# Two-layer network with state-space mixing, attention and gated feed-forward

A Trainium2 kernel in raw Bass, and a series of changes to it. Each change is traced through the code, then its result is given.

SP streams weight slabs from `wstream` into two slots of `raw`; ACT copies each slab into `whi`, DVE puts the remainder into `wlo`, and PE sums three products per block into a PSUM bank. ACT and DVE empty the banks, apply tanh, exp and the gates, and write the high and low halves that feed the next stage. gpsimd issues the remaining loads and moves the state-space blocks through `scr_u`, `scr_y` and `toep`. PE, ACT, DVE and gpsimd loop over L = 2 layers, and SP over the slabs of both. Semaphores whose wait values grow with the layer and trip index order the engines, several of them given starting counts by DVE memsets of `tiny`, and `dve.drain()` separates dependent Vector operations.

## The inputs

The reference program's inputs, by name, type and shape:

~~~text
x: float32 [1, 512, 1024]
positions: int32 [1, 512]
w_in: float32 [2, 1024, 5400]
ssm_a_re: float32 [2, 32, 64]
ssm_a_im: float32 [2, 32, 64]
ssm_log_dt: float32 [2, 32]
ssm_b_re: float32 [2, 32, 64, 16]
ssm_b_im: float32 [2, 32, 64, 16]
ssm_c_re: float32 [2, 32, 16, 64]
ssm_c_im: float32 [2, 32, 16, 64]
ssm_d: float32 [2, 512]
ssm_w_glu: float32 [2, 512, 1024]
pool_w: float32 [2, 4, 128, 128]
pool_scale: float32 [2, 512]
cmp_pos: float32 [2, 2, 32, 64]
cmp_w1: float32 [2, 2, 2048, 256]
cmp_b1: float32 [2, 2, 256]
cmp_w2: float32 [2, 2, 256, 64]
w_branch: float32 [2, 3, 512, 1024]
w_out: float32 [2, 1024, 1024]
ln_g: float32 [2, 2, 1024]
ln_b: float32 [2, 2, 1024]
ffn_w_in: float32 [2, 1024, 5632]
ffn_w_out: float32 [2, 2816, 1024]
~~~

## The kernel

This version passes the check below. Parts that the changes do not touch are left out, as marked.

~~~python
import math
from contextlib import ExitStack
import numpy as np
import concourse.bass as bass
from concourse import mybir
D, S, L, P = 1024, 512, 2, 128
KD = D // P
FF = 2816
KF = FF // P
HD, CH, NCMP, CSTR = 64, 256, 31, 16
SG, SC, SN = 32, 16, 64
TAP, NCH = 8, S // 8
GP = SG // 2
ALPHA = (2 * L) ** 0.25
EPS = 1e-5
NEG = -1e30
SCALE = HD ** -0.5
GELU_A, GELU_B = 0.044715, math.sqrt(2.0 / math.pi)
MAGIC = 12582912.0
TWO_PI_1 = 6.28125
TWO_PI_2 = 0.00193500518798828125
TWO_PI_3 = 2 * math.pi - TWO_PI_1 - TWO_PI_2
PI_F = 3.1415925
# ... lines 24 to 28 left out
OGL = OB2 + 4 * NB2
OC = OGL + NGL
OO = OC + 2 * NC
OF = OO + NO
OG = OF + NF
NSLAB = OG + NG
ACT_OUTS = OGL
DGL, DC, DO, DF = 0, 8, 40, 48
DG = DF + 44
DVE_OUTS = DG + 8
SM = {}
# ... lines 40 to 45 left out
NSM = _at
CN = {}
# ... lines 48 to 51 left out
NCN = _at
def build_program(nc, wstream, w1s, smalls, norms, consts, xin, pos, out):
    f32, f32r, i32 = mybir.dt.float32, mybir.dt.float32r, mybir.dt.int32
    ACT = mybir.ActivationFunctionType
    ALU = mybir.AluOpType
    AX = mybir.AxisListType
    ds = bass.ds
    ADD, SUB, MUL, MAX, MIN = ALU.add, ALU.subtract, ALU.mult, ALU.max, ALU.min
    scr_u = nc.dram_tensor("scratch_u", (P, SC // 2 * NCH), f32).ap()
    scr_y = nc.dram_tensor("scratch_y", (P, SC // 2 * NCH), f32).ap()
    base = -(-nc.sbuf_base // 32) * 32
    used = {}
    def place(name, at, shape, dt=f32):
        n = 1
        for d in shape[1:]:
            n *= d
        used[name] = (at, at + n)
        return nc.alloc_sbuf_tensor_at(name, shape, dt, offset=base + 4 * at)
    top = [0]
    def own(name, shape, dt=f32):
        n = 1
        for d in shape[1:]:
            n *= d
        n = -(-n // 8) * 8
        t = place(name, top[0], shape, dt)
        top[0] += n
        return t
# ... lines 79 to 81 left out
    xl = own("xl", [P, KD, S], f32r)
    raw = own("raw", [P, 2, 1024])
    whi = own("whi", [P, 2, 1024], f32r)
    wlo = own("wlo", [P, 2, 1024], f32r)
    big_at = top[0]
    top[0] += 2 * KF * S
    hh = place("hh", big_at, [P, KF, S], f32r)
    hl = place("hl", big_at + KF * S, [P, KF, S], f32r)
    gates = place("gates", big_at, [P, 16, S])
    r1 = place("r1", big_at, [P, KD, S])
# ... lines 92 to 99 left out
    ys_at = top[0]
    ysh = own("ysh", [P, 4, S], f32r)
    ysl = own("ysl", [P, 4, S], f32r)
    mgh = place("mgh", ys_at, [P, KD, S], f32r)
    mgl = place("mgl", xf_at, [P, KD, S], f32r)
    cos_t = own("cos_t", [P, S])
    sin_t = own("sin_t", [P, S])
    kv_at = top[0]
    kro = own("kro", [P, 2, S])
    vtok = own("vtok", [P, 2, 4, P])
    toep = own("toep", [P, 8, P])
    sm = own("sm", [P, NSM])
    nrm = own("nrm", [P, L, 32])
    cn = own("cn", [P, NCN])
    kct = own("kct", [P, NCMP])
    vct = own("vct", [32, 2, HD])
    gq = own("gq", [P, 4, 24])
    tiny = own("tiny", [P, 64])
    carry = own("carry", [1, 8])
    pa = place("pa", big_at + 8192, [P, 10, S])
    at = big_at + 8192 + 10 * S
    def more(name, shape):
        nonlocal at
        t = place(name, at, shape)
        at += -(-int(np.prod(shape[1:])) // 8) * 8
        return t
# ... lines 126 to 189 left out
    with ctx:
        ps = ctx.enter_context(nc.psum_tensor("ps", [P, 8, S], f32))
        def sem(name):
            return ctx.enter_context(nc.semaphore(name))
# ... lines 194 to 218 left out
        pool_ready, mix_psum, mix_hi, mix_ready = sem("pool_ready"), sem("mix_psum"), sem("mix_hi"), sem("mix_ready")
        glu_tanh, glu_raw, glu_hi, glu_ready = sem("glu_tanh"), sem("glu_raw"), sem("glu_hi"), sem("glu_ready")
        mg_tanh, mg_raw, mg_hi, mg_ready = sem("mg_tanh"), sem("mg_raw"), sem("mg_hi"), sem("mg_ready")
        r_ready, rt_psum, stats_done, var_ready, sd_ready, ln_bc, ln_psum, ln_norm, ln_x = (
            sem(n) for n in ("r_ready", "rt_psum", "stats_done", "var_ready", "sd_ready", "ln_bc", "ln_psum", "ln_norm", "ln_x"))
        ff_tanh, ff_raw, ff_hi, ff_ready = sem("ff_tanh"), sem("ff_raw"), sem("ff_hi"), sem("ff_ready")
        r_kept, out_done = sem("r_kept"), sem("out_done")
        block = ctx.enter_context(nc.Block())
        def smv(name, *shape):
            a, b = SM[name]
            v = sm[:, a:b]
            if len(shape) == 2:
                v = v.rearrange("p (a b) -> p a b", a=shape[0])
            return v
        def cnv(name):
            a, b = CN[name]
            return cn[:, a:b]
        def bc(ap, axis, n):
            v = ap.unsqueeze(axis)
            shape = list(v.shape)
            shape[axis] = n
            return v.to_broadcast(shape)
        @block.sync
        def _(sp):
            with sp.Fori(0, L * NSLAB // 2) as h:
                for s in range(2):
                    sp.wait_ge(lo_ready, h * 2 + (s + 1))
                    sp.dma_start(raw[:, s, :], wstream[ds(h * 2 + s, 1), :, :].rearrange("a p n -> p (a n)"))\
                        .then_inc(raw_loaded[s], 16)
            sp.wait_ge(lo_ready, L * NSLAB + 1)
            sp.dma_start(raw[:, 0, :], wstream[L * NSLAB - 1, :, :]).then_inc(raw_loaded[0], 16)
            sp.wait_ge(x_ready, 4 + 8 * L)
            sp.dma_start(out, xf[:, :, :]).then_inc(out_done, 16)
            sp.wait_ge(out_done, 16)
        @block.gpsimd
        def _(pool):
            def wait(signal, value):
                pool.drain()
                pool.wait_ge(signal, value)
                pool.tensor_tensor(carry[:, 0:1], carry[:, 1:2], carry[:, 1:2], ADD)
            pool.dma_start(xf[:, :, :], xin).then_inc(x_in, 16)
            pool.dma_start(cn[:, :], consts).then_inc(consts_in, 16)
            pool.dma_start(nrm[:, :, :], norms).then_inc(consts_in, 16)
            pool.dma_start(kro[:, 0, :].bitcast(i32), pos.partition_broadcast(P)).then_inc(consts_in, 16)
            pool.memset(toep[:, :, :], 0.0).then_inc(toep_zero, 1)
            pool.memset(carry[:, :], 0.0).then_inc(toep_zero, 1)
            pool.wait_ge(toep_zero, 2)
            with pool.Fori(0, L) as l:
                wait(mix_ready, l * 4)
                pool.dma_start(sm[:, :], smalls[ds(l, 1), :, :].rearrange("a p n -> p (a n)")).then_inc(small_in, 16)
                wait(dve_out_freed, l * DVE_OUTS + 4)
                for j in range(2):
                    pool.dma_start(w1[:, j, :], w1s[ds(l * 2 + j, 1), :, :].rearrange("a p n -> p (a n)")).then_inc(w1_in[j], 16)
                for j in range(2):
                    wait(z_perm, l * 2 + (j + 1))
                    for e in range(2):
                        for h in range(2):
                            pool.dma_start(z2[64 * e:64 * e + 64, j, h, :], zpm[64 * h:64 * h + 64, j, e, :]).then_inc(z2_in[j], 16)
                with pool.Fori(0, 4) as j:
                    b = l * 4 + j
                    wait(ubl_ready, b + 1)
                    for t in range(TAP):
                        pool.dma_start(scr_u[SC * t:SC * t + SC, :].rearrange("c (g n) -> g c n", n=NCH), ubl[:, t, :]).then_inc(u_stored, 16)
                    wait(u_stored, (b + 1) * 128)
                    pool.dma_start(u8[:, :, :].rearrange("p g n -> p (g n)"), scr_u).then_inc(u8_in, 16)
                    wait(ka_ready, b + 1)
                    for t in range(TAP):
                        pool.dma_start(toep[SC * t:SC * t + SC, :, SC * t:P], kam[:, :, 0:P - SC * t]).then_inc(toep_in, 16)
                    wait(y8_ready, b + 1)
                    pool.dma_start(scr_y, y8[:, :, :].rearrange("p g n -> p (g n)")).then_inc(y_stored, 16)
                    wait(y_stored, b * 16 + 16)
                    for t in range(TAP):
                        pool.dma_start(yfm[:, t, :], scr_y[SC * t:SC * t + SC, :].rearrange("c (g n) -> g c n", n=NCH)).then_inc(yfm_in, 16)
        @block.tensor
        def _(pe):
            def products(bank, slot, blocks, hi, lo, first=True, last=True):
                for i, (blk, k) in enumerate(blocks):
                    wh = whi[:, slot, blk * P:blk * P + P]
                    wl = wlo[:, slot, blk * P:blk * P + P]
                    pe.matmul(ps[:, bank, :], wh, hi[:, k, :], start=first and i == 0, stop=False)
                    pe.matmul(ps[:, bank, :], wh, lo[:, k, :], start=False, stop=False)
                    m = pe.matmul(ps[:, bank, :], wl, hi[:, k, :], start=False, stop=last and i == len(blocks) - 1)
                return m
            all_k = [(k, k) for k in range(KD)]
            def x_slab(h, c, bank, freed, o):
                pe.wait_ge(lo_ready, h * 2 + (c + 3))
                pe.wait_ge(freed, o)
                products(bank, c % 2, all_k, xh, xl).then_inc(slab_done, 1)
            ident = cnv("ident")
            pe.wait_ge(consts_in, 48)
            with pe.Fori(0, L) as l:
                hl_ = l * (NSLAB // 2)
                ao = l * ACT_OUTS
                do = l * DVE_OUTS
                pe.wait_ge(x_ready, l * 8 + 4)
                pe.wait_ge(small_in, l * 16 + 16)
                pe.wait_ge(dve_out_freed, do + 4)
                wg = smv("wg", KD, 24)
                for t in range(4):
# ... lines 318 to 321 left out
                with pe.Fori(0, NA1 // 2) as i:
                    for c in range(2):
                        x_slab(hl_ + i, c, c, act_out_freed, ao + i * 2 + (c + 1))
                for i in range(3):
                    pe.wait_ge(act_out_freed, ao + 2 + (i + 1))
                    pe.matmul(ps[:, 4 + i, :], cnv("rot"), pa[:, i, :], start=True, stop=True).then_inc(krot_psum, 1)
                pe.wait_ge(act_out_freed, ao + 2 + 6)
                for v in range(2):
                    for t in range(4):
                        m = pe.transpose(ps[:, 2 + v, P * t:P * t + P], pa[:, 4 + v, P * t:P * t + P], ident)
                    m.then_inc(vtok_psum, 1)
                with pe.Fori(0, NA2 // 2) as i:
                    for c in range(2):
                        x_slab(hl_ + (OA2 // 2) + i, c, c, act_out_freed, ao + OA2 + i * 2 + (c + 1))
                for j in range(2):
                    pe.wait_ge(z_ready, l * 2 + (j + 1))
# ... lines 338 to 357 left out
                with pe.Fori(0, 4) as j:
                    b = l * 4 + j
                    h = hl_ + OB1 // 2 + j
                    for c in range(2):
                        x_slab(h, c, c, act_out_freed, ao + OB1 + j * 2 + (c + 1))
                    pe.wait_ge(mats_ready, b + 1)
                    pe.wait_ge(kc_ready, l + 1)
                    pe.wait_ge(y8_ready, b)
                    for q in range(2):
                        for g in range(4):
                            m = pe.transpose(ps[:, 4 + q, P * g:P * g + P], vmat[:, q, g, :], ident)
                    m.then_inc(vt_psum, 1)
                    for par in range(2):
                        rows = slice(64 * par, 64 * par + 64)
# ... lines 372 to 388 left out
                        for gp in range(4):
                            o = ps[:, 6 + par, gp * NCH:(gp + 1) * NCH]
                            pe.matmul(o, toep[:, 2 * gp + par, :], u8[:, 2 * gp + par, :], start=True, stop=False)
                            pe.matmul(o, wmat[rows, 0, gp, SC:9 * SC], hst[rows, 0, gp, 0:NCH], start=False, stop=False)
                            m = pe.matmul(o, wmat[rows, 1, gp, SC:9 * SC], hst[rows, 1, gp, 0:NCH], start=False, stop=True)
                    m.then_inc(y_psum, 1)
                with pe.Fori(0, 4) as j:
                    b = l * 4 + j
                    h = hl_ + OB2 // 2 + j * 2
                    def slab(c):
                        x_slab(h, c, c % 2, act_out_freed, ao + OB2 + j * 4 + (c + 1))
                    slab(0)
                    slab(1)
                    pe.wait_ge(act_out_freed, ao + OB2 + j * 4 + 3)
                    pe.wait_ge(y8_ready, l * 4 + 4)
                    pe.matmul(ps[:, 6, :], cnv("rot"), qraw[:, :], start=True, stop=True).then_inc(q_rot_psum, 1)
                    slab(2)
                    pe.wait_ge(q_ready, b + 1)
                    for kv in range(2):
                        rows = slice(64 * kv, 64 * kv + 64)
                        for t in range(4):
                            m = pe.matmul(ps[:, 4 + kv, NCMP * t:NCMP * t + NCMP], qro[rows, P * t:P * t + P], kct[rows, :],
                                          start=True, stop=True)
                    m.then_inc(cs_psum, 1)
                    slab(3)
                    def scores(s):
                        kv, t = s // 4, s % 4
                        rows = slice(64 * kv, 64 * kv + 64)
                        n = P * (t + 1)
                        for br in range(2):
                            m = pe.matmul(ps[:, 4 + br, 0:n], qro[rows, P * t:P * t + P], kro[rows, br, 0:n], start=True, stop=True)
                        m.then_inc(s_psum, 1)
                    pe.wait_ge(cs_shift, b + 1)
                    scores(0)
                    pe.wait_ge(cs_ready, b + 1)
                    for i in range(8):
                        m = pe.transpose(ps[0:NCMP, 2 + i // 4, P * (i % 4):P * (i % 4) + P], pc[:, i, :], ident)
                    m.then_inc(cs_tpsum, 1)
                    pe.wait_ge(vtok_ready, l + 1)
                    for s in range(8):
                        kv, t = s // 4, s % 4
                        pe.wait_ge(s_ready, b * 8 + (s + 1))
                        if s == 0:
                            pe.wait_ge(cs_tready, b + 1)
                        for br in range(2):
# ... lines 434 to 450 left out
                pe.wait_ge(o_ready, l * 4 + 5)
                for g in range(4):
                    src = (pla if g % 2 == 0 else plb)[:, g, :]
                    pe.matmul(ps[:, 4 + g, :], wp[:, g, :], src, start=True, stop=True).then_inc(mix_psum, 1)
                four = [(k, k) for k in range(4)]
                four_up = [(4 + k, k) for k in range(4)]
                with pe.Fori(0, NGL // 2) as i:
                    h = hl_ + OGL // 2 + i
                    pe.wait_ge(ys_ready, l * 4 + 4)
                    pe.wait_ge(act_out_freed, ao + ACT_OUTS + 2)
                    for c in range(2):
                        pe.wait_ge(lo_ready, h * 2 + (c + 3))
                        pe.wait_ge(dve_out_freed, do + DGL + i * 4 + (2 * c + 2))
                        products(2 * c, c, four, ysh, ysl)
                        products(2 * c + 1, c, four_up, ysh, ysl).then_inc(slab_done, 1)
                with pe.Fori(0, 2) as i:
                    pe.wait_ge(glu_ready, l * 4 + 4)
                    pe.wait_ge(mix_ready, l * 4 + 4)
                    for c in range(10):
                        q = c % 5
                        h = hl_ + OC // 2 + i * 5
                        first = do + DC + i * 16 + (8 * (c // 5))
                        bank = (0, 2, 0, 1, 2)[q]
                        if q in (2, 3):
                            x_slab(h, c, bank, dve_out_freed, first + (4 + (q - 2) + 1))
                            continue
                        pe.wait_ge(lo_ready, h * 2 + (c + 3))
                        pe.wait_ge(dve_out_freed, first + {0: 2, 1: 4, 4: 8}[q])
                        hi, lo = {0: (glh, gll), 1: (plh, pll), 4: (nsh, nsl)}[q]
                        products(bank, c % 2, four, hi, lo)
                        products(bank + 1, c % 2, four_up, hi, lo).then_inc(slab_done, 1)
                def to_tokens(rbuf, m, count):
                    pe.wait_ge(r_ready, count + 1)
                    pe.wait_ge(stats_done, count + 1)
                    for t in range(4):
                        x = pe.transpose(ps[:, 4 + m % 2, P * t:P * t + P], rbuf[:, m, P * t:P * t + P], ident)
                    x.then_inc(rt_psum, 1)
                def spread(n):
                    pe.wait_ge(ln_bc, n + 1)
                    for w in range(2):
                        for t in range(4):
                            x = pe.transpose(ps[:, 6 + w, P * t:P * t + P], lnbc[:, w, t, :], ident)
                    x.then_inc(ln_psum, 1)
                pe.wait_ge(mg_ready, l * 4 + 4)
                for c in range(NO):
                    pe.wait_ge(lo_ready, (hl_ + OO // 2) * 2 + (c + 3))
                    pe.wait_ge(dve_out_freed, do + DO + (c + 1))
                    products(c % 4, c % 2, all_k, mgh, mgl).then_inc(slab_done, 1)
                    if c:
# ... lines 500 to 502 left out
                with pe.Fori(0, NF // 4) as i:
                    for c in range(4):
                        h = hl_ + OF // 2 + i * 2
                        pe.wait_ge(lo_ready, h * 2 + (c + 3))
                        pe.wait_ge(dve_out_freed, do + DF + i * 4 + (c + 1))
                        for k in range(KD):
                            if c == 0 and k % 2 == 0:
                                pe.wait_ge(x_ready, l * 8 + (4 + k // 2 + 1))
                            m = products(c, c % 2, [(k, k)], xh, xl, k == 0, k == KD - 1)
                        m.then_inc(slab_done, 1)
                with pe.Fori(0, 4) as i:
                    pe.wait_ge(ff_ready, l * KF + KF)
                    for o in range(2):
                        for q in range(3):
                            c = 3 * o + q
                            pe.wait_ge(lo_ready, (hl_ + OG // 2 + i * 3) * 2 + (c + 3))
                            if q == 0:
                                pe.wait_ge(dve_out_freed, do + DG + i * 2 + (o + 3))
                            blocks = [(k, 8 * q + k) for k in range(min(8, KF - 8 * q))]
                            products(o, c % 2, blocks, hh, hl, q == 0, q == 2).then_inc(slab_done, 1)
                            if q == 0 and o == 1:
# ... lines 524 to 527 left out
        def _(act):
            def split_hi(h, c):
                act.wait_ge(raw_loaded[c % 2], (h + (c // 2 + 1)) * 16)
                act.wait_ge(slab_done, h * 2 + (c + 1))
                act.activation(whi[:, c % 2, :], raw[:, c % 2, :], ACT.Copy).then_inc(hi_ready, 1)
            def slab_out(h, c):
                act.wait_ge(slab_done, h * 2 + (c + 3))
            def ln_part(rbuf, l, w, n):
                act.wait_ge(var_ready, n + 1)
                act.activation(lnrs[:, :], lnrs[:, :], ACT.Sqrt).then_inc(sd_ready, 1)
                for g in range(4):
                    act.wait_ge(ln_norm, n * 4 + (g + 1))
                    for m in (2 * g, 2 * g + 1):
                        gain = nrm[:, ds(l, 1), 16 * w + m]
                        shift = nrm[:, ds(l, 1), 16 * w + 8 + m]
                        act.activation(xh[:, m, :], rbuf[:, m, :], ACT.Identity, bias=shift, scale=gain)
                        x = act.activation(rbuf[:, m, :], rbuf[:, m, :], ACT.Identity, bias=shift, scale=gain)
                    x.then_inc(ln_x, 1)
# ... lines 546 to 552 left out
            with act.Fori(0, L) as l:
# ... lines 554 to 556 left out
                def project(n, off, dst):
                    with act.Fori(0, n // 2) as i:
                        h = hl_ + off // 2 + i
                        for c in range(2):
                            split_hi(h, c + 1)
                            slab_out(h, c)
                            act.activation(pa[:, ds(i * 2 + (dst + c), 1), :].rearrange("p a n -> p (a n)"), ps[:, c, :], ACT.Copy)\
                               .then_inc(act_out_freed, 1)
                project(NA1, OA1, 0)
                act.wait_ge(vtok_psum, l * 2 + 2)
                act.activation(vtok[:, :, :, :].rearrange("p v t d -> p (v t d)"), ps[:, 2:4, :].rearrange("p b n -> p (b n)"), ACT.Copy)\
                   .then_inc(vtok_ready, 1)
                project(NA2, OA2, 6)
                act.wait_ge(hid_psum, l + 1)
# ... lines 571 to 583 left out
                with act.Fori(0, 4) as j:
                    b = l * 4 + j
                    h = hl_ + OB1 // 2 + j
                    split_hi(h, 1)
                    slab_out(h, 0)
                    act.activation(upool[:, ds(j, 1), :].rearrange("p a n -> p (a n)"), ps[:, 0, :], ACT.Copy).then_inc(act_out_freed, 1)
                    split_hi(h, 2)
                    slab_out(h, 1)
                    act.activation(gates[:, ds(j, 1), :].rearrange("p a n -> p (a n)"), ps[:, 1, :], ACT.Tanh, scale=0.5).then_inc(act_out_freed, 1)
                    act.wait_ge(vt_psum, b + 1)
                    act.activation(vt[:, :, :, :].rearrange("p q g n -> p (q g n)"), ps[:, 4:6, :].rearrange("p b n -> p (b n)"), ACT.Copy)\
                       .then_inc(vt_ready, 1)
                    act.wait_ge(ka_psum, b + 1)
                    for par in range(2):
                        x = act.activation(kam[:, :, :].rearrange("p (g q) n -> p q g n", q=2)[:, par, :, :],
                                           ps[0:SC, 6 + par, :].rearrange("p (g n) -> p g n", g=4), ACT.Copy)
                    x.then_inc(ka_ready, 1)
                    act.wait_ge(y_psum, b + 1)
                    for par in range(2):
                        x = act.activation(y8[:, :, :].rearrange("p (g q) n -> p q g n", q=2)[:, par, :, :],
                                           ps[:, 6 + par, 0:4 * NCH].rearrange("p (g n) -> p g n", g=4), ACT.Copy)
                    x.then_inc(y8_ready, 1)
                    act.wait_ge(gelu_arg, l * 5 + j + 2)
                    act.activation(ygt[:, :], ygt[:, :], ACT.Tanh, scale=GELU_B).then_inc(gelu_tanh, 1)
                    act.wait_ge(ygelu_ready, b + 1)
                    act.activation(ysh[:, ds(j, 1), :].rearrange("p a n -> p (a n)"), yd[:, :], ACT.Copy, scale=0.5).then_inc(ys_hi, 1)
                with act.Fori(0, 4) as j:
                    b = l * 4 + j
                    h = hl_ + OB2 // 2 + j * 2
                    split_hi(h, 1)
                    slab_out(h, 0)
                    act.wait_ge(q_ready, b)
                    act.activation(qraw[:, :], ps[:, 0, :], ACT.Copy).then_inc(act_out_freed, 1)
                    def gate(c):
                        slab_out(h, c)
                        act.activation(gates[:, ds(j * 3 + (3 + c), 1), :].rearrange("p a n -> p (a n)"), ps[:, c % 2, :], ACT.Tanh, scale=0.5)\
                           .then_inc(act_out_freed, 1)
                    split_hi(h, 2)
                    gate(1)
# ... lines 623 to 628 left out
                    def exps(s):
                        n = P * (s % 4 + 1)
                        act.wait_ge(s_max, b * 8 + (s + 1))
                        for br in range(2):
                            x = act.activation(prob[:, s % 2, br, 0:n], ps[:, 4 + br, 0:n], ACT.Exp, scale=SCALE,
                                               bias=tiny[:, 28 + 8 * (s % 2) + br:29 + 8 * (s % 2) + br],
                                               accum_out=tiny[:, 30 + 8 * (s % 2) + br:31 + 8 * (s % 2) + br])
                        x.then_inc(s_exp, 1)
                    exps(0)
# ... lines 638 to 673 left out
                with act.Fori(0, NF // 4) as i:
                    h = hl_ + OF // 2 + i * 2
                    for c in range(4):
                        split_hi(h, c + 1)
                        if c % 2 == 0:
                            slab_out(h, c)
                            act.activation(ft[:, c // 2, :], ps[:, c, :], ACT.Tanh, scale=0.5).then_inc(ff_tanh, 1)
                        else:
                            act.wait_ge(ff_raw, l * KF + i * 2 + (c // 2 + 1))
                            act.activation(hh[:, ds(i * 2 + c // 2, 1), :].rearrange("p a n -> p (a n)"), fb[:, c // 2, :], ACT.Copy, scale=0.5)\
                               .then_inc(ff_hi, 1)
# ... lines 685 to 693 left out
        def _(dve):
            def split_lo(h, c):
                dve.wait_ge(hi_ready, h * 2 + (c + 1))
                dve.tensor_tensor(wlo[:, c % 2, :], raw[:, c % 2, :], whi[:, c % 2, :].bitcast(f32), SUB).then_inc(lo_ready, 1)
            def slab_out(h, c):
                dve.wait_ge(slab_done, h * 2 + (c + 3))
            def tt(o, a, b, op):
                return dve.tensor_tensor(o, a, b, op)
            def cmul(orr, oi, ar, ai, br, bi, t1, t2, conj=False, neg_i=False):
                tt(t1, ar, br, MUL)
                tt(t2, ai, bi, MUL)
                dve.drain()
                tt(orr, t1, t2, ADD if conj else SUB)
                dve.drain()
                tt(t1, ar, bi, MUL)
                tt(t2, ai, br, MUL)
                dve.drain()
                if neg_i:
                    return dve.scalar_tensor_tensor(oi, t1, -1.0, t2, MUL, SUB)
                return tt(oi, t1, t2, SUB if conj else ADD)
# ... lines 714 to 726 left out
            def gelu(y, t, n):
                tt(t, y, y, MUL)
                dve.drain()
                dve.tensor_scalar(t, t, GELU_A, 1.0, MUL, ADD)
                dve.drain()
                tt(t, t, y, MUL).then_inc(gelu_arg, 1)
                dve.wait_ge(gelu_tanh, n + 1)
                return dve.scalar_tensor_tensor(t, t, 1.0, y, ADD, MUL)
            def residual(dst, m, bank, x_m):
                dve.scalar_tensor_tensor(dst, xh[:, x_m, :].bitcast(f32), ALPHA, ps[:, bank, :], MUL, ADD).then_inc(dve_out_freed, 1)
                dve.drain()
                return dve.scalar_tensor_tensor(dst, xl[:, x_m, :].bitcast(f32), ALPHA, dst, MUL, ADD).then_inc(r_ready, 1)
            def stats(m, bank, count):
                dve.wait_ge(rt_psum, count + 1)
                for t in range(4):
                    x = dve.bn_stats(lnst[:, t, m, :], ps[:, bank, P * t:P * t + P])
                x.then_inc(stats_done, 1)
            def ln_part(rbuf, n):
# ... lines 745 to 755 left out
                for g in range(5):
# ... lines 757 to 761 left out
                    if g:
                        dve.wait_ge(ln_x, n * 4 + g)
                        tt(xl[:, 2 * g - 2:2 * g, :], rbuf[:, 2 * g - 2:2 * g, :], xh[:, 2 * g - 2:2 * g, :].bitcast(f32), SUB).then_inc(x_ready, 1)
            dve.memset(tiny[:, 0:1], 0.0).then_inc(lo_ready, 2)
            dve.memset(tiny[:, 1:2], 0.0).then_inc(slab_done, 2)
            dve.memset(tiny[:, 2:3], 0.0).then_inc(act_out_freed, 2)
            dve.memset(tiny[:, 3:4], 0.0).then_inc(dve_out_freed, 4)
            dve.memset(tiny[:, 4:5], 0.0).then_inc(stats_done, 2)
            dve.memset(tiny[:, 5:6], 0.0).then_inc(o_ready, 1)
            dve.wait_ge(consts_in, 48)
            dve.tensor_copy(kro[:, 1, :], kro[:, 0, :].bitcast(i32))
            dve.drain()
            dve.tensor_scalar(sin_t[:, :], kro[:, 1, :], cnv("inv"), None, MUL)
            dve.drain()
            to_phase(sin_t[:, :], cos_t[:, :], kro[:, 1, :]).then_inc(rope_arg, 1)
            for g in range(4):
# ... lines 778 to 782 left out
            with dve.Fori(0, L) as l:
                hl_ = l * (NSLAB // 2)
                ao = l * ACT_OUTS
                with dve.Fori(0, NA1 // 2) as i:
                    for c in range(2):
# ... lines 788 to 790 left out
                for i in range(3):
# ... lines 792 to 801 left out
                    dve.drain()
                dve.memset(tiny[:, 0:1], 0.0).then_inc(z_perm, 1)
                dve.tensor_copy(zpm[:, 1, :, :].rearrange("p e m -> p m e"), pa[:, 3, :].rearrange("p (m e) -> p m e", e=2)).then_inc(z_perm, 1)
                with dve.Fori(0, NA2 // 2) as i:
                    for c in range(2):
# ... lines 807 to 867 left out
                with dve.Fori(0, 4) as j:
                    b = l * 4 + j
                    h = hl_ + OB1 // 2 + j
                    split_lo(h, 1)
                    dve.wait_ge(act_out_freed, ao + 2 + OB1)
                    u = pa[:, ds(j + 6, 1), :].rearrange("p a (n t) -> p (a t) n", t=TAP)
                    dve.tensor_copy(ubl[:, :, :], u).then_inc(ubl_ready, 1)
                    g4 = ds(j * 4, 4)
                    def par_c(name):
                        return smv(name, GP, SC)[:, g4, :]
                    def bch_t(q):
                        return bch[:, q, :, :]
# ... lines 880 to 882 left out
                    def over(tab, q, n):
                        return tab[:, q, :, g4].rearrange("p t g -> p g t").unsqueeze(3).to_broadcast([P, 4, n, SC])
                    def taps(x, n):
                        return x.unsqueeze(2).to_broadcast([P, 4, n, SC])
# ... lines 887 to 914 left out
                    o = ysl[:, ds(j, 1), :].rearrange("p a n -> p (a n)")
                    dve.scalar_tensor_tensor(o, ygt[:, :], 0.5, ysh[:, ds(j, 1), :].rearrange("p a n -> p (a n)").bitcast(f32), MUL, SUB).then_inc(ys_ready, 1)
                with dve.Fori(0, 4) as j:
                    b = l * 4 + j
# ... lines 919 to 924 left out
                    dve.drain()
                    tt(qro[:, :], qt1[:, :], qt2[:, :], ADD).then_inc(q_ready, 1)
                    split_lo(h, 3)
                    dve.wait_ge(cs_psum, b + 1)
# ... lines 929 to 935 left out
                    def max_part(s):
                        t = s % 4
                        dve.wait_ge(s_psum, b * 8 + (s + 1))
                        v = ps[:, 4:6, P * t:P * t + P]
                        tt(v, v, bc(cnv("dmask"), 1, 2), ADD)
                        dve.drain()
                        dve.tensor_reduce(tiny[:, 24:26], ps[:, 4:6, 0:P * (t + 1)], AX.X, MAX)
                        dve.drain()
                        dve.tensor_scalar(tiny[:, 28 + 8 * (s % 2):30 + 8 * (s % 2)], tiny[:, 24:26], -SCALE, None, MUL).then_inc(s_max, 1)
                    split_lo(h, 4)
                    dve.wait_ge(cs_exp, b + 1)
# ... lines 947 to 992 left out
                for g in range(4):
                    dve.wait_ge(mix_hi, l * 4 + (g + 1))
                    dve.scalar_tensor_tensor(pll[:, g, :], ps[:, 4 + g, :], smv("psc")[:, g:g + 1], plh[:, g, :].bitcast(f32), MUL, SUB)\
                       .then_inc(mix_ready, 1)
                with dve.Fori(0, NGL // 2) as i:
                    h = hl_ + OGL // 2 + i
                    for c in range(2):
# ... lines 1000 to 1004 left out
                        dve.scalar_tensor_tensor(gll[:, o, :].rearrange("p a n -> p (a n)"), gv[:, :], 0.5,
                                                 glh[:, o, :].rearrange("p a n -> p (a n)").bitcast(f32), MUL, SUB).then_inc(glu_ready, 1)
                        dve.drain()
                        dve.memset(tiny[:, 0:1], 0.0).then_inc(dve_out_freed, 2)
                with dve.Fori(0, 2) as i:
                    h = hl_ + OC // 2 + i * 5
                    for c in range(10):
                        split_lo(h, c + 1)
                        q, pr = c % 5, c // 5
                        flat = "p b n -> p (b n)"
                        if q in (0, 1):
                            dst = (acc, tmp)[q]
                            dve.drain()
                            slab_out(h, c)
                            dve.scalar_tensor_tensor(dst[:, :, :].rearrange(flat), gates[:, ds(i * 4 + (2 * pr + 8 * q), 2), :].rearrange(flat), 1.0,
                                                     ps[:, 2 * q:2 * q + 2, :].rearrange(flat), ADD, MUL).then_inc(dve_out_freed, 2)
                        if q == 4:
                            slab_out(h, c)
                            dve.wait_ge(mg_tanh, l * 4 + i * 2 + (pr + 1))
                            dve.scalar_tensor_tensor(tmp[:, :, :].rearrange(flat), tg2[:, :, :].rearrange(flat), 1.0,
                                                     ps[:, 2:4, :].rearrange(flat), ADD, MUL).then_inc(dve_out_freed, 4)
                        if q in (1, 4):
                            dve.drain()
                            x = tt(acc[:, :, :], acc[:, :, :], tmp[:, :, :], ADD)
                            dve.drain()
                        if q == 4:
                            x.then_inc(mg_raw, 1)
                            dve.wait_ge(mg_hi, l * 4 + i * 2 + (pr + 1))
                            o = ds(i * 4 + 2 * pr, 2)
                            dve.scalar_tensor_tensor(mgl[:, o, :], acc[:, :, :], 0.5, mgh[:, o, :].bitcast(f32), MUL, SUB).then_inc(mg_ready, 1)
                for c in range(NO):
                    split_lo(hl_ + OO // 2, c + 1)
                    slab_out(hl_ + OO // 2, c)
                    residual(r1[:, c, :], c, c % 4, c)
                    if c:
                        stats(c - 1, 4 + (c - 1) % 2, l * 16 + (c - 1))
                stats(NO - 1, 5, l * 16 + (NO - 1))
                ln_part(r1, l * 2)
                with dve.Fori(0, NF // 4) as i:
                    h = hl_ + OF // 2 + i * 2
                    for c in range(4):
                        split_lo(h, c + 1)
                        p = c // 2
                        if c % 2 == 0:
                            dve.wait_ge(ff_tanh, l * KF + i * 2 + (p + 1))
                            dve.scalar_tensor_tensor(fa[:, p, :], ft[:, p, :], 1.0, ps[:, c, :], ADD, MUL)
                        else:
                            dve.drain()
                            slab_out(h, c)
                            tt(fb[:, p, :], fa[:, p, :], ps[:, c, :], MUL).then_inc(ff_raw, 1)
                            dve.wait_ge(ff_hi, l * KF + i * 2 + (p + 1))
                            o = ds(i * 2 + p, 1)
                            dve.scalar_tensor_tensor(hl[:, o, :].rearrange("p a n -> p (a n)"), fb[:, p, :], 0.5,
                                                     hh[:, o, :].rearrange("p a n -> p (a n)").bitcast(f32), MUL, SUB).then_inc(ff_ready, 1)
                            dve.drain()
                            dve.memset(tiny[:, 0:1], 0.0).then_inc(dve_out_freed, 2)
                with dve.Fori(0, 4) as i:
                    h = hl_ + OG // 2 + i * 3
                    for o in range(2):
                        for q in range(3):
                            split_lo(h, 3 * o + q + 1)
                        slab_out(h, 3 * o + 2)
                        m1 = ds(i * 2 + o, 1)
                        flat = "p a n -> p (a n)"
                        dve.scalar_tensor_tensor(rst[:, o, :], xh[:, m1, :].rearrange(flat).bitcast(f32), ALPHA, ps[:, o, :], MUL, ADD).then_inc(dve_out_freed, 1)
                        dve.drain()
                        dve.scalar_tensor_tensor(rst[:, o, :], xl[:, m1, :].rearrange(flat).bitcast(f32), ALPHA, rst[:, o, :], MUL, ADD).then_inc(r_ready, 1)
# ... lines 1072 to 1079 left out
def packed(v):
# ... lines 1081 to 1084 left out
    def chunks(w, cols):
        return w[:, cols].reshape(-1, P, len(cols)).transpose(1, 0, 2)
    for l in range(L):
        n = 0
        def put(*parts):
            nonlocal n
            at = 0
            for part in parts:
                stream[l, n, :, at:at + part.shape[1], :] = part
                at += part.shape[1]
            n += 1
        def cols(a):
            return np.arange(a, a + P)
# ... lines 1098 to 1130 left out
    def fill(name, x):
        a, b = SM[name]
        sm[:, :, a:b] = x.reshape(L, P, b - a)
    def by_state(x):
        return np.moveaxis(x.reshape(L, GP, 2 * SN, *x.shape[3:]), 1, 2)
# ... lines 1136 to 1156 left out
    def const(name, x):
        a, b = CN[name]
        cn[:, a:b] = x.reshape(P, b - a)
# ... lines 1160 to 1177 left out
    const("inv", np.tile(inv, 4))
# ... lines 1179 to 1181 left out
def kernel(**inputs):
    import concourse.bacc as bacc
    from concourse.bass_utils import run_bass_kernel_spmd
    arrays = {k: np.ascontiguousarray(a) for k, a in packed({k: np.asarray(a) for k, a in inputs.items()}).items()}
    nc = bacc.Bacc("TRN2", target_bir_lowering=False, num_devices=1)
    args = {k: nc.dram_tensor(k, a.shape, mybir.dt.from_np(a.dtype), kind="ExternalInput").ap() for k, a in arrays.items()}
    out = nc.dram_tensor("out", (P, KD, S), mybir.dt.float32, kind="ExternalOutput").ap()
    build_program(nc, out=out, **args)
    r = run_bass_kernel_spmd(nc, [arrays], core_ids=[0])
    y = r.results[0]["out"]
    return np.ascontiguousarray(y.transpose(1, 0, 2).reshape(D, S).T)[None]
~~~

## The check

Each version is built for the chip and then run in the instruction-level simulator with its race detector on. The run must end, and the outputs must be finite and agree with the reference within bounds. A version can fail by a data race (a PSUM bank conflict among them), a semaphore race, a deadlock, NaN or inf, wrong values, a read of memory that it has not written, or a refusal by the build. The simulator fills memory that was never written with NaN and refuses most reads of bytes that still belong to an earlier tile.

## Change 1, to the kernel above

~~~diff
--- before.py
+++ after.py
@@ -264,7 +264,7 @@
             pool.memset(carry[:, :], 0.0).then_inc(toep_zero, 1)
             pool.wait_ge(toep_zero, 2)
             with pool.Fori(0, L) as l:
-                wait(mix_ready, l * 4)
+                wait(mix_ready, l * 4 + 1)
                 pool.dma_start(sm[:, :], smalls[ds(l, 1), :, :].rearrange("a p n -> p (a n)")).then_inc(small_in, 16)
                 wait(dve_out_freed, l * DVE_OUTS + 4)
                 for j in range(2):
@@ -362,7 +362,7 @@
                         x_slab(h, c, c, act_out_freed, ao + OB1 + j * 2 + (c + 1))
                     pe.wait_ge(mats_ready, b + 1)
                     pe.wait_ge(kc_ready, l + 1)
-                    pe.wait_ge(y8_ready, b)
+                    pe.wait_ge(y8_ready, b + 1)
                     for q in range(2):
                         for g in range(4):
                             m = pe.transpose(ps[:, 4 + q, P * g:P * g + P], vmat[:, q, g, :], ident)
@@ -400,10 +400,10 @@
                     slab(0)
                     slab(1)
                     pe.wait_ge(act_out_freed, ao + OB2 + j * 4 + 3)
-                    pe.wait_ge(y8_ready, l * 4 + 4)
+                    pe.wait_ge(y8_ready, l * 4 + 5)
                     pe.matmul(ps[:, 6, :], cnv("rot"), qraw[:, :], start=True, stop=True).then_inc(q_rot_psum, 1)
                     slab(2)
-                    pe.wait_ge(q_ready, b + 1)
+                    pe.wait_ge(q_ready, b + 2)
                     for kv in range(2):
                         rows = slice(64 * kv, 64 * kv + 64)
                         for t in range(4):
@@ -612,7 +612,7 @@
                     h = hl_ + OB2 // 2 + j * 2
                     split_hi(h, 1)
                     slab_out(h, 0)
-                    act.wait_ge(q_ready, b)
+                    act.wait_ge(q_ready, b + 1)
                     act.activation(qraw[:, :], ps[:, 0, :], ACT.Copy).then_inc(act_out_freed, 1)
                     def gate(c):
                         slab_out(h, c)
@@ -768,6 +768,9 @@
             dve.memset(tiny[:, 3:4], 0.0).then_inc(dve_out_freed, 4)
             dve.memset(tiny[:, 4:5], 0.0).then_inc(stats_done, 2)
             dve.memset(tiny[:, 5:6], 0.0).then_inc(o_ready, 1)
+            dve.memset(tiny[:, 6:7], 0.0).then_inc(mix_ready, 1)
+            dve.memset(tiny[:, 7:8], 0.0).then_inc(y8_ready, 1)
+            dve.memset(tiny[:, 8:9], 0.0).then_inc(q_ready, 1)
             dve.wait_ge(consts_in, 48)
             dve.tensor_copy(kro[:, 1, :], kro[:, 0, :].bitcast(i32))
             dve.drain()
~~~

The change raises `mix_ready`, `y8_ready` and `q_ready` once each at start-up through DVE memsets of `tiny`, and adds one to the value in several of the waits on them. Two things are to be checked: whether gpsimd's `wait(y8_ready, b + 1)` holds the `scr_y` store until ACT has written that block's `y8`, and whether PE's `pe.wait_ge(mix_ready, l * 4 + 4)` covers all four `pll` writes.

`y8_ready` has two sources: one count from `dve.memset(tiny[:, 7:8], 0.0).then_inc(y8_ready, 1)` and one per block from ACT's `x.then_inc(y8_ready, 1)`. Once block b has been copied it stands at b + 2. gpsimd still asks for `wait(y8_ready, b + 1)`, so at l = 0, j = 0 it needs 1, and the memset alone supplies that. ACT writes `y8` behind `act.wait_ge(y_psum, b + 1)`, and gpsimd's wait before this one is on `ka_ready`, which ACT raises ahead of that copy. Nothing holds the `scr_y` store, and in the first block it reads `y8` before ACT has written it.

`mix_ready` starts at 1 and gains one per `pll` write, so `l * 4 + 4` is met after three writes. The neighbouring `pe.wait_ge(glu_ready, l * 4 + 4)` needs the layer's fourth `gll` write, which DVE makes after all four `pll` writes and after three of the loop's `dve.drain()` calls. That wait covers `pll`; the break is the unwritten `y8`.

Verdict: it reads memory that it has not written, or goes out of bounds.

Result: the version read memory that it had not written, or went out of bounds.

~~~text
RuntimeError: Attempt to read data for sbuf tensor y8_100 (id: 57) accessed memory that's potentially conflicting with
  - w1_59 (line 69, 
~~~

## Change 2, to the kernel above

~~~diff
--- before.py
+++ after.py
@@ -253,16 +253,14 @@
         @block.gpsimd
         def _(pool):
             def wait(signal, value):
-                pool.drain()
                 pool.wait_ge(signal, value)
-                pool.tensor_tensor(carry[:, 0:1], carry[:, 1:2], carry[:, 1:2], ADD)
+                pool.wait_ge(toep_zero, 1)
             pool.dma_start(xf[:, :, :], xin).then_inc(x_in, 16)
             pool.dma_start(cn[:, :], consts).then_inc(consts_in, 16)
             pool.dma_start(nrm[:, :, :], norms).then_inc(consts_in, 16)
             pool.dma_start(kro[:, 0, :].bitcast(i32), pos.partition_broadcast(P)).then_inc(consts_in, 16)
             pool.memset(toep[:, :, :], 0.0).then_inc(toep_zero, 1)
-            pool.memset(carry[:, :], 0.0).then_inc(toep_zero, 1)
-            pool.wait_ge(toep_zero, 2)
+            pool.wait_ge(toep_zero, 1)
             with pool.Fori(0, L) as l:
                 wait(mix_ready, l * 4)
                 pool.dma_start(sm[:, :], smalls[ds(l, 1), :, :].rearrange("a p n -> p (a n)")).then_inc(small_in, 16)
~~~

The change replaces the drain and the `carry` addition in the gpsimd `wait` helper with a second wait on `toep_zero`, and removes the memset of `carry`. Two things are to be checked: whether every DMA issued after `wait` is ordered behind its signal by the semaphore waits alone, and whether `toep_zero` at 1 means that the `toep` memset has finished before DMAs write `toep`.

The helper keeps `pool.wait_ge(signal, value)` with every caller's value, and gpsimd itself issues the DMAs behind it. The Trainium skill, page "DMA: Bandwidth & Descriptors", puts a semaphore wait on the issuing sequencer before dispatch and names the full completion count as the ordering an author has. Eight stores into `scr_u` add 8 × 16 = 128, so `wait(u_stored, (b + 1) * 128)` holds the `u8` load until all have landed. `wait(y_stored, b * 16 + 16)` does the same for the one store into `scr_y`. The removed addition touched only `carry`, so its removal leaves every DMA ordered behind its signal.

`toep_zero` is now raised by one instruction, `pool.memset(toep[:, :, :], 0.0).then_inc(toep_zero, 1)`. An increment attached to an engine instruction fires on its completion, and a gpsimd instruction completes when all eight cores are done. `pool.wait_ge(toep_zero, 1)` stands ahead of `pool.Fori(0, L)`, and every `toep` DMA is inside. The helper's second wait is therefore already met at each call and cannot block. With the addition gone, nothing reads the unwritten `carry`.

Verdict: it passes the check.

Result: the version passed the check.

## Change 3, to the kernel above

~~~diff
--- before.py
+++ after.py
@@ -463,9 +463,9 @@
                         pe.wait_ge(dve_out_freed, do + DGL + i * 4 + (2 * c + 2))
                         products(2 * c, c, four, ysh, ysl)
                         products(2 * c + 1, c, four_up, ysh, ysl).then_inc(slab_done, 1)
+                pe.wait_ge(glu_ready, l * 4 + 4)
+                pe.wait_ge(mix_ready, l * 4 + 4)
                 with pe.Fori(0, 2) as i:
-                    pe.wait_ge(glu_ready, l * 4 + 4)
-                    pe.wait_ge(mix_ready, l * 4 + 4)
                     for c in range(10):
                         q = c % 5
                         h = hl_ + OC // 2 + i * 5
@@ -510,8 +510,8 @@
                                 pe.wait_ge(x_ready, l * 8 + (4 + k // 2 + 1))
                             m = products(c, c % 2, [(k, k)], xh, xl, k == 0, k == KD - 1)
                         m.then_inc(slab_done, 1)
+                pe.wait_ge(ff_ready, l * KF + KF)
                 with pe.Fori(0, 4) as i:
-                    pe.wait_ge(ff_ready, l * KF + KF)
                     for o in range(2):
                         for q in range(3):
                             c = 3 * o + q
~~~

The change moves the PE waits on `glu_ready`, `mix_ready` and `ff_ready` from inside their loops to just before them. Two things are to be checked: whether one wait on `glu_ready` and `mix_ready` orders every iteration's reads of `glh`, `gll`, `plh` and `pll` after their writes, and whether `ff_ready` can reach `l * KF + KF` before any work of the loop behind it.

Both values, `l * 4 + 4` on `glu_ready` and on `mix_ready`, contain l and not i. DVE raises `mix_ready` once per `pll` write, four per layer, and `glu_ready` once per `gll` write, also four: `dve_out_freed` gains two per step and runs from `DGL` = 0 to `DC` = 8. Each of those writes subtracts `plh` or `glh`, so the high halves are already in place. In the old loop the waits were the first instructions of trip 0, exactly where they stand now. Trip 1 only repeated the same condition, so every read of the four buffers stays behind it.

`l * KF + KF` also has no i, with KF = 2816 / 128 = 22. DVE raises `ff_ready` twice per trip of its `NF // 4` loop, filling the 22 blocks of `hl` in 11 trips. Those steps need `slab_done` from PE's `NF // 4` loop, which precedes the wait, and `ff_tanh` and `ff_hi` from ACT. The splits run one slab ahead, and the last, into the next loop's first slab, needs only earlier slabs done. The count completes without the loop behind the wait.

Verdict: it passes the check.

Result: the version passed the check.

## Change 4, on top of change 2

~~~diff
--- before.py
+++ after.py
@@ -253,8 +253,9 @@
         @block.gpsimd
         def _(pool):
             def wait(signal, value):
+                pool.drain()
                 pool.wait_ge(signal, value)
-                pool.wait_ge(toep_zero, 1)
+                pool.tensor_tensor(carry[:, 0:1], carry[:, 1:2], carry[:, 1:2], ADD)
             pool.dma_start(xf[:, :, :], xin).then_inc(x_in, 16)
             pool.dma_start(cn[:, :], consts).then_inc(consts_in, 16)
             pool.dma_start(nrm[:, :, :], norms).then_inc(consts_in, 16)
@@ -262,13 +263,13 @@
             pool.memset(toep[:, :, :], 0.0).then_inc(toep_zero, 1)
             pool.wait_ge(toep_zero, 1)
             with pool.Fori(0, L) as l:
-                wait(mix_ready, l * 4)
+                pool.wait_ge(mix_ready, l * 4)
                 pool.dma_start(sm[:, :], smalls[ds(l, 1), :, :].rearrange("a p n -> p (a n)")).then_inc(small_in, 16)
-                wait(dve_out_freed, l * DVE_OUTS + 4)
+                pool.wait_ge(dve_out_freed, l * DVE_OUTS + 4)
                 for j in range(2):
                     pool.dma_start(w1[:, j, :], w1s[ds(l * 2 + j, 1), :, :].rearrange("a p n -> p (a n)")).then_inc(w1_in[j], 16)
                 for j in range(2):
-                    wait(z_perm, l * 2 + (j + 1))
+                    pool.wait_ge(z_perm, l * 2 + (j + 1))
                     for e in range(2):
                         for h in range(2):
                             pool.dma_start(z2[64 * e:64 * e + 64, j, h, :], zpm[64 * h:64 * h + 64, j, e, :]).then_inc(z2_in[j], 16)
~~~

The change restores the drain and the `carry` addition in the gpsimd `wait` helper, and turns the three waits ahead of the inner gpsimd loop into plain semaphore waits. Two things are to be checked: whether the plain `z_perm` wait orders the `z2` DMAs after the writes of `zpm`, and whether `carry[:, 1:2]` has been written before the helper's `tensor_tensor` reads it.

DVE raises `z_perm` twice per layer: once by a memset of `tiny` behind `dve.drain()`, and once by the `tensor_copy` into `zpm[:, 1, :, :]` itself. `pool.wait_ge(z_perm, l * 2 + (j + 1))` asks for the first count at j = 0 and the second at j = 1. gpsimd issues the `z2` DMAs, and its sequencer passes this wait before dispatching them. The plain form orders them as the helper did, so this place holds.

The restored helper runs `pool.tensor_tensor(carry[:, 0:1], carry[:, 1:2], carry[:, 1:2], ADD)`, which reads column 1 of `carry` and writes only column 0. The version it starts from had dropped the memset of `carry`, and this diff does not bring it back: the only gpsimd memset ahead of the loop is that of `toep`. The first call still using the helper is `wait(ubl_ready, b + 1)` at l = 0, j = 0, and its addition reads a column that has never been written. The sum lands in `carry[:, 0:1]`, which feeds no DMA, so a chip's results would not suffer; the check forbids the read itself.

Verdict: it reads memory that it has not written, or goes out of bounds.

Result: the version read memory that it had not written, or went out of bounds.

~~~text
RuntimeError: Attempt to read data for sbuf tensor carry_83 (id: 40) accessed memory that's uninitialized
~~~

## Change 5, to the kernel above

~~~diff
--- before.py
+++ after.py
@@ -264,7 +264,7 @@
             pool.memset(carry[:, :], 0.0).then_inc(toep_zero, 1)
             pool.wait_ge(toep_zero, 2)
             with pool.Fori(0, L) as l:
-                wait(mix_ready, l * 4)
+                wait(mix_ready, l * 4 + 1)
                 pool.dma_start(sm[:, :], smalls[ds(l, 1), :, :].rearrange("a p n -> p (a n)")).then_inc(small_in, 16)
                 wait(dve_out_freed, l * DVE_OUTS + 4)
                 for j in range(2):
@@ -284,7 +284,7 @@
                     wait(ka_ready, b + 1)
                     for t in range(TAP):
                         pool.dma_start(toep[SC * t:SC * t + SC, :, SC * t:P], kam[:, :, 0:P - SC * t]).then_inc(toep_in, 16)
-                    wait(y8_ready, b + 1)
+                    wait(y8_ready, b + 2)
                     pool.dma_start(scr_y, y8[:, :, :].rearrange("p g n -> p (g n)")).then_inc(y_stored, 16)
                     wait(y_stored, b * 16 + 16)
                     for t in range(TAP):
@@ -362,7 +362,7 @@
                         x_slab(h, c, c, act_out_freed, ao + OB1 + j * 2 + (c + 1))
                     pe.wait_ge(mats_ready, b + 1)
                     pe.wait_ge(kc_ready, l + 1)
-                    pe.wait_ge(y8_ready, b)
+                    pe.wait_ge(y8_ready, b + 1)
                     for q in range(2):
                         for g in range(4):
                             m = pe.transpose(ps[:, 4 + q, P * g:P * g + P], vmat[:, q, g, :], ident)
@@ -400,10 +400,10 @@
                     slab(0)
                     slab(1)
                     pe.wait_ge(act_out_freed, ao + OB2 + j * 4 + 3)
-                    pe.wait_ge(y8_ready, l * 4 + 4)
+                    pe.wait_ge(y8_ready, l * 4 + 5)
                     pe.matmul(ps[:, 6, :], cnv("rot"), qraw[:, :], start=True, stop=True).then_inc(q_rot_psum, 1)
                     slab(2)
-                    pe.wait_ge(q_ready, b + 1)
+                    pe.wait_ge(q_ready, b + 2)
                     for kv in range(2):
                         rows = slice(64 * kv, 64 * kv + 64)
                         for t in range(4):
@@ -465,7 +465,7 @@
                         products(2 * c + 1, c, four_up, ysh, ysl).then_inc(slab_done, 1)
                 with pe.Fori(0, 2) as i:
                     pe.wait_ge(glu_ready, l * 4 + 4)
-                    pe.wait_ge(mix_ready, l * 4 + 4)
+                    pe.wait_ge(mix_ready, l * 4 + 5)
                     for c in range(10):
                         q = c % 5
                         h = hl_ + OC // 2 + i * 5
@@ -612,7 +612,7 @@
                     h = hl_ + OB2 // 2 + j * 2
                     split_hi(h, 1)
                     slab_out(h, 0)
-                    act.wait_ge(q_ready, b)
+                    act.wait_ge(q_ready, b + 1)
                     act.activation(qraw[:, :], ps[:, 0, :], ACT.Copy).then_inc(act_out_freed, 1)
                     def gate(c):
                         slab_out(h, c)
@@ -768,6 +768,9 @@
             dve.memset(tiny[:, 3:4], 0.0).then_inc(dve_out_freed, 4)
             dve.memset(tiny[:, 4:5], 0.0).then_inc(stats_done, 2)
             dve.memset(tiny[:, 5:6], 0.0).then_inc(o_ready, 1)
+            dve.memset(tiny[:, 6:7], 0.0).then_inc(mix_ready, 1)
+            dve.memset(tiny[:, 7:8], 0.0).then_inc(y8_ready, 1)
+            dve.memset(tiny[:, 8:9], 0.0).then_inc(q_ready, 1)
             dve.wait_ge(consts_in, 48)
             dve.tensor_copy(kro[:, 1, :], kro[:, 0, :].bitcast(i32))
             dve.drain()
~~~

The change raises `mix_ready`, `y8_ready` and `q_ready` once each at start-up through DVE memsets of `tiny`, and adds one to the value in waits on them across gpsimd, PE and ACT. Two things are to be checked: whether every wait on these three semaphores accounts for the extra count, and whether `y8_ready`, raised by both DVE and ACT, reaches `b + 2` only after that block's `y8` write.

The three memsets add one count each, and the printed code has seven waits on these semaphores. On `mix_ready`, gpsimd asks for `l * 4 + 1` and PE for `l * 4 + 5`. On `y8_ready`, gpsimd asks for `b + 2`, and PE for `b + 1` and `l * 4 + 5`. On `q_ready`, PE asks for `b + 2` and ACT for `b + 1`. Each is the base value plus one, so each demands the same number of working increments. At l = 1, for instance, the `sm` load needs 5, the memset plus all four `pll` writes of layer 0. The memsets stand ahead of `dve.wait_ge(consts_in, 48)` and wait for no other engine, so the waits that formerly asked for 0 are met and nothing circles.

`y8_ready` gets at most one count from DVE; the rest are ACT's, one per block. A value of `b + 2` therefore contains at least b + 1 from ACT. The last of those is attached to the second `par` copy of block b, so the `scr_y` store is issued after that block's `y8` is written.

Verdict: it passes the check.

Result: the version passed the check.

## Change 6, on top of change 2

~~~diff
--- before.py
+++ after.py
@@ -115,7 +115,6 @@
     vct = own("vct", [32, 2, HD])
     gq = own("gq", [P, 4, 24])
     tiny = own("tiny", [P, 64])
-    carry = own("carry", [1, 8])
     pa = place("pa", big_at + 8192, [P, 10, S])
     at = big_at + 8192 + 10 * S
     def more(name, shape):
@@ -268,23 +267,23 @@
                 for j in range(2):
                     pool.dma_start(w1[:, j, :], w1s[ds(l * 2 + j, 1), :, :].rearrange("a p n -> p (a n)")).then_inc(w1_in[j], 16)
                 for j in range(2):
-                    wait(z_perm, l * 2 + (j + 1))
+                    pool.wait_ge(z_perm, l * 2 + (j + 1))
                     for e in range(2):
                         for h in range(2):
                             pool.dma_start(z2[64 * e:64 * e + 64, j, h, :], zpm[64 * h:64 * h + 64, j, e, :]).then_inc(z2_in[j], 16)
                 with pool.Fori(0, 4) as j:
                     b = l * 4 + j
-                    wait(ubl_ready, b + 1)
+                    pool.wait_ge(ubl_ready, b + 1)
                     for t in range(TAP):
                         pool.dma_start(scr_u[SC * t:SC * t + SC, :].rearrange("c (g n) -> g c n", n=NCH), ubl[:, t, :]).then_inc(u_stored, 16)
-                    wait(u_stored, (b + 1) * 128)
+                    pool.wait_ge(u_stored, (b + 1) * 128)
                     pool.dma_start(u8[:, :, :].rearrange("p g n -> p (g n)"), scr_u).then_inc(u8_in, 16)
-                    wait(ka_ready, b + 1)
+                    pool.wait_ge(ka_ready, b + 1)
                     for t in range(TAP):
                         pool.dma_start(toep[SC * t:SC * t + SC, :, SC * t:P], kam[:, :, 0:P - SC * t]).then_inc(toep_in, 16)
-                    wait(y8_ready, b + 1)
+                    pool.wait_ge(y8_ready, b + 1)
                     pool.dma_start(scr_y, y8[:, :, :].rearrange("p g n -> p (g n)")).then_inc(y_stored, 16)
-                    wait(y_stored, b * 16 + 16)
+                    pool.wait_ge(y_stored, b * 16 + 16)
                     for t in range(TAP):
                         pool.dma_start(yfm[:, t, :], scr_y[SC * t:SC * t + SC, :].rearrange("c (g n) -> g c n", n=NCH)).then_inc(yfm_in, 16)
         @block.tensor
~~~

The change removes the `carry` allocation and turns the gpsimd waits on `z_perm` and inside the inner loop into plain semaphore waits. Two things are to be checked: whether `pool.wait_ge(u_stored, (b + 1) * 128)` alone orders the `u8` load after all eight stores into `scr_u`, and whether the `toep` DMAs come after both the `toep` memset and the writes of `kam`.

In each block the loop over `TAP` = 8 issues eight stores into `scr_u`, each adding 16 to `u_stored`, so a block adds 128. By block b = l * 4 + j exactly (b + 1) * 8 stores have been issued, whose full sum is (b + 1) * 128. No later store is in flight to fill the count early, so the value is reached only when every store has given its full 16, and a full 16 means its data has landed. gpsimd passes this wait before it issues the `u8` load. The helper added only a wait on `toep_zero` at 1.

That `toep_zero` condition is met once, by `pool.wait_ge(toep_zero, 1)` ahead of `pool.Fori(0, L)`; its only increment is attached to the `toep` memset and fires on completion. Every `toep` DMA is inside the loop and so behind it. ACT writes `kam` in two `par` copies and raises `ka_ready` on the second, once per block, so `pool.wait_ge(ka_ready, b + 1)` demands this block's pair. `carry` has no reader left in the version it starts from, so dropping it is safe.

Verdict: it passes the check.

Result: the version passed the check.

## Change 7, on top of change 2

~~~diff
--- before.py
+++ after.py
@@ -115,7 +115,6 @@
     vct = own("vct", [32, 2, HD])
     gq = own("gq", [P, 4, 24])
     tiny = own("tiny", [P, 64])
-    carry = own("carry", [1, 8])
     pa = place("pa", big_at + 8192, [P, 10, S])
     at = big_at + 8192 + 10 * S
     def more(name, shape):
@@ -422,7 +421,6 @@
                     for i in range(8):
                         m = pe.transpose(ps[0:NCMP, 2 + i // 4, P * (i % 4):P * (i % 4) + P], pc[:, i, :], ident)
                     m.then_inc(cs_tpsum, 1)
-                    pe.wait_ge(vtok_ready, l + 1)
                     for s in range(8):
                         kv, t = s // 4, s % 4
                         pe.wait_ge(s_ready, b * 8 + (s + 1))
@@ -452,18 +450,18 @@
                     pe.matmul(ps[:, 4 + g, :], wp[:, g, :], src, start=True, stop=True).then_inc(mix_psum, 1)
                 four = [(k, k) for k in range(4)]
                 four_up = [(4 + k, k) for k in range(4)]
+                pe.wait_ge(ys_ready, l * 4 + 4)
+                pe.wait_ge(act_out_freed, ao + ACT_OUTS + 2)
                 with pe.Fori(0, NGL // 2) as i:
                     h = hl_ + OGL // 2 + i
-                    pe.wait_ge(ys_ready, l * 4 + 4)
-                    pe.wait_ge(act_out_freed, ao + ACT_OUTS + 2)
                     for c in range(2):
                         pe.wait_ge(lo_ready, h * 2 + (c + 3))
                         pe.wait_ge(dve_out_freed, do + DGL + i * 4 + (2 * c + 2))
                         products(2 * c, c, four, ysh, ysl)
                         products(2 * c + 1, c, four_up, ysh, ysl).then_inc(slab_done, 1)
+                pe.wait_ge(glu_ready, l * 4 + 4)
+                pe.wait_ge(mix_ready, l * 4 + 4)
                 with pe.Fori(0, 2) as i:
-                    pe.wait_ge(glu_ready, l * 4 + 4)
-                    pe.wait_ge(mix_ready, l * 4 + 4)
                     for c in range(10):
                         q = c % 5
                         h = hl_ + OC // 2 + i * 5
~~~

The change removes the `carry` allocation and PE's `vtok_ready` wait, and moves four other PE waits ahead of their loops. Two things are to be checked: whether PE's remaining waits order its reads of `vtok` after ACT's copy into it, and whether the single waits on `ys_ready` and `act_out_freed` cover what every iteration of the following loop reads and overwrites.

ACT makes one copy into `vtok` per layer, ahead of `project(NA2, OA2, 6)` and its state-space loop. That loop fills `y8` for four blocks per layer and raises `y8_ready` after each. The Trainium skill, page "TensorE: Matmul & The Clock Gate", calls ACT strict FIFO, with no reordering, so the layer's last `y8` copy comes after the `vtok` copy. In every trip of the attention loop PE passes `pe.wait_ge(y8_ready, l * 4 + 4)` before the spot where the `vtok_ready` wait stood. That count includes all four `y8` blocks of layer l, so the `vtok` reads remain ordered.

`l * 4 + 4` on `ys_ready` and `ao + ACT_OUTS + 2` on `act_out_freed` contain no i. The first demands all four `ysl` writes, each computed from its `ysh`; the second demands the two starting counts plus all `ACT_OUTS` counts of the layer. Trip 0 had these waits as its first instructions, the place they now hold. What changes per trip, `lo_ready` and `dve_out_freed` for banks 0 to 3, is still awaited inside. The `glu_ready` and `mix_ready` values are free of i too, and `carry` has no reader.

Verdict: it passes the check.

Result: the version passed the check.

## Change 8, on top of change 7

~~~diff
--- before.py
+++ after.py
@@ -421,6 +421,7 @@
                     for i in range(8):
                         m = pe.transpose(ps[0:NCMP, 2 + i // 4, P * (i % 4):P * (i % 4) + P], pc[:, i, :], ident)
                     m.then_inc(cs_tpsum, 1)
+                    pe.wait_ge(vtok_ready, l + 1)
                     for s in range(8):
                         kv, t = s // 4, s % 4
                         pe.wait_ge(s_ready, b * 8 + (s + 1))
@@ -450,10 +451,10 @@
                     pe.matmul(ps[:, 4 + g, :], wp[:, g, :], src, start=True, stop=True).then_inc(mix_psum, 1)
                 four = [(k, k) for k in range(4)]
                 four_up = [(4 + k, k) for k in range(4)]
-                pe.wait_ge(ys_ready, l * 4 + 4)
-                pe.wait_ge(act_out_freed, ao + ACT_OUTS + 2)
                 with pe.Fori(0, NGL // 2) as i:
                     h = hl_ + OGL // 2 + i
+                    pe.wait_ge(ys_ready, l * 4 + 4)
+                    pe.wait_ge(act_out_freed, ao + ACT_OUTS + 2)
                     for c in range(2):
                         pe.wait_ge(lo_ready, h * 2 + (c + 3))
                         pe.wait_ge(dve_out_freed, do + DGL + i * 4 + (2 * c + 2))
@@ -506,8 +507,8 @@
                                 pe.wait_ge(x_ready, l * 8 + (4 + k // 2 + 1))
                             m = products(c, c % 2, [(k, k)], xh, xl, k == 0, k == KD - 1)
                         m.then_inc(slab_done, 1)
+                pe.wait_ge(ff_ready, l * KF + KF)
                 with pe.Fori(0, 4) as i:
-                    pe.wait_ge(ff_ready, l * KF + KF)
                     for o in range(2):
                         for q in range(3):
                             c = 3 * o + q
@@ -700,7 +701,6 @@
                 tt(t2, ai, bi, MUL)
                 dve.drain()
                 tt(orr, t1, t2, ADD if conj else SUB)
-                dve.drain()
                 tt(t1, ar, bi, MUL)
                 tt(t2, ai, br, MUL)
                 dve.drain()
~~~

The change puts PE's `vtok_ready`, `ys_ready` and `act_out_freed` waits back inside their loops, moves the `ff_ready` wait ahead of its loop, and removes one drain from `cmul`. Two things are to be checked: whether the hoisted `ff_ready` wait covers all reads of `hh` and `hl`, and whether `cmul` rewrites `t1` and `t2` only after the operation into `orr` has read them.

`l * KF + KF` contains l and not i, and the wait was the first instruction of trip 0. DVE raises `ff_ready` once per block of `hl`, after waiting on `ff_hi` for ACT's `hh` block, so KF = 22 counts cover both buffers. The loop reads blocks `8 * q + k`: eight, eight and six, which is 22. The single wait orders every trip's reads.

In `cmul`, `tt(orr, t1, t2, ADD if conj else SUB)` reads `t1` and `t2`. The very next Vector operation is now `tt(t1, ar, bi, MUL)`, which overwrites `t1`, and the one after it, `tt(t2, ai, br, MUL)`, overwrites `t2`. The `tt` into `orr` raises no semaphore, and `cmul` has no wait. The `dve.drain()` ahead of `orr` orders only the earlier products; the deleted one stood exactly between the read of `t1` and its rewrite. The write into `t1` is met first and has no ordering against that read; `t2` has the same fault one operation later. The Vector engine is drawn consuming one operation's last input before the next issues, so the rule broken is the race detector's.

Verdict: it fails with a data race.

Result: the version failed with a data race.

~~~text
RaceCondition: Single-core race (core 0)
WRITE(lam_86) without proper synchronization with prior op READ(lam_86) which is DVE instruction #69, but this WRITE is only synchronized with DVE instructions through #68.
Prior Instruction I-3466 : DVE TensorTensor out=[dt.float32@php_88_set+32:[[288, 128], [1, 16]]] in=[dt.float32@lam_86_set+16:[[288, 128], [1, 16]], dt.float32@lam_86_set+160:[[288, 128], [1, 16]]] op=AluOpType.subtract 
Current Instruction I-3467 : DVE TensorTensor out=[dt.float32@lam_86_set+16:[[288, 128], [1, 16]]] in=[dt.float32@php_88_set+16:[[288, 128], [1, 16]], dt.float32@php_88_set+160:[[288, 128], [1, 16]]] op=AluOpType.mult 
~~~
